# A change to a kernel

A Trainium2 kernel in Tile for eight cores. Each change is traced through the code before it is run; then its result is given, and at the end why.

## The inputs

From the reference program:

~~~python
D_MODEL = 1024
BATCH = 1
SEQ = 512
DEPTH = 2
CHUNK = 64
Q_BLOCK = 128
EPS = 1e-6
GLA_WIDTH = D_MODEL // 2
GLA_HEADS = 4
GLA_DK = GLA_WIDTH // 2 // GLA_HEADS
GLA_DV = GLA_WIDTH // GLA_HEADS
GLA_RANK = 16
GLA_TAU = 16.0
DIFF_WIDTH = D_MODEL - GLA_WIDTH
DIFF_HEADS = 4
DIFF_DH = DIFF_WIDTH // DIFF_HEADS // 2
DIFF_DV = 2 * DIFF_DH
D_FF = ((8 * D_MODEL // 3 + 127) // 128) * 128
CONV_W = 3
IN_SPLITS = (GLA_HEADS * GLA_DK, GLA_HEADS * GLA_DK, GLA_WIDTH, GLA_WIDTH, GLA_RANK,
             2 * DIFF_HEADS * DIFF_DH, 2 * DIFF_HEADS * DIFF_DH, DIFF_HEADS * DIFF_DV)
IN_COLS = sum(IN_SPLITS)
kernel_name = "hybrid_gla_diffattn_convffn_chunk_causal"
_drawn_inputs = setup_float32
def setup_float32(seed: int = 0) -> dict:
    key = jax.random.key(0)
    ks = jax.random.split(key, 20)
    f32 = jnp.float32
    nrm = lambda k, shape, s: jax.random.normal(k, shape, f32) * s
    res_scale = (2 * DEPTH) ** -0.5
    return {
        "x": jax.random.normal(ks[0], (BATCH, SEQ, D_MODEL), f32),
        "norm1_g": 1.0 + nrm(ks[1], (DEPTH, D_MODEL), 0.02),
        "w_in": nrm(ks[2], (DEPTH, D_MODEL, IN_COLS), D_MODEL ** -0.5),
        "gla_w_gk_up": nrm(ks[3], (DEPTH, GLA_RANK, GLA_HEADS * GLA_DK), GLA_RANK ** -0.5),
        "gla_b_gk": nrm(ks[4], (DEPTH, GLA_HEADS * GLA_DK), 0.1),
        "gla_norm_g": 1.0 + nrm(ks[5], (DEPTH, GLA_DV), 0.02),
        "diff_q_norm_g": 1.0 + nrm(ks[6], (DEPTH, DIFF_DH), 0.02),
        "diff_k_norm_g": 1.0 + nrm(ks[7], (DEPTH, DIFF_DH), 0.02),
        "diff_lam_q1": nrm(ks[8], (DEPTH, DIFF_DH), 0.1),
        "diff_lam_k1": nrm(ks[9], (DEPTH, DIFF_DH), 0.1),
        "diff_lam_q2": nrm(ks[10], (DEPTH, DIFF_DH), 0.1),
        "diff_lam_k2": nrm(ks[11], (DEPTH, DIFF_DH), 0.1),
        "diff_sub_g": 1.0 + nrm(ks[12], (DEPTH, DIFF_DV), 0.02),
        "w_out": nrm(ks[13], (DEPTH, D_MODEL, D_MODEL), D_MODEL ** -0.5 * res_scale),
        "norm2_g": 1.0 + nrm(ks[14], (DEPTH, D_MODEL), 0.02),
        "ffn_w_up": nrm(ks[15], (DEPTH, D_MODEL, 2 * D_FF), D_MODEL ** -0.5),
        "ffn_conv_w": nrm(ks[16], (DEPTH, CONV_W, 2 * D_FF), CONV_W ** -0.5),
        "ffn_conv_b": nrm(ks[17], (DEPTH, 2 * D_FF), 0.02),
        "ffn_w_down": nrm(ks[18], (DEPTH, D_FF, D_MODEL), D_FF ** -0.5 * res_scale),
    }
def setup_float32(seed=0):
    import zlib
    import numpy as np
    out = dict(_drawn_inputs(seed))
    spreads = {}
    factors = {'norm1_g': 3.041,
     'gla_b_gk': 4.268,
     'gla_norm_g': 8.0,
     'diff_q_norm_g': 7.536,
     'diff_k_norm_g': 7.431,
     'diff_lam_q1': 4.458,
     'diff_lam_q2': 3.177,
     'diff_lam_k2': 4.015,
     'diff_sub_g': 21.966,
     'norm2_g': 4.877,
     'ffn_conv_b': 4.993}
    for name, (base, spread) in spreads.items():
        noise = np.random.default_rng([zlib.crc32(name.encode()), seed]).standard_normal(out[name].shape)
        drawn = base * np.exp(spread * noise) if base else spread * noise
        out[name] = __import__('jax').numpy.asarray(drawn.astype(out[name].dtype))
    for name, factor in factors.items():
        out[name] = (out[name] * factor).astype(out[name].dtype)
    return out
def setup_inputs():
    return {k: jnp.asarray(v).astype(jnp.bfloat16) for k, v in setup_float32(0).items()}
~~~

## The kernel

This version passes the check below. Parts that the changes do not touch are left out, as marked.

~~~python
import math
import numpy as np
import concourse.bass as bass
from concourse import mybir
from concourse.masks import make_identity
BF = mybir.dt.bfloat16
F16 = mybir.dt.float16
F32 = mybir.dt.float32
F32R = mybir.dt.float32r
OP = mybir.AluOpType
AF = mybir.ActivationFunctionType
AX = mybir.AxisListType
CORES = ("core_a", "core_b", "hbm")
XS = 16.0
EPS = 1e-6
NEG = -1e30
T = 256
NB = (8, 8, 6)
def input_shard_spec():
    return {
        "x": (None, None, CORES),
        "norm1_g": (None, CORES),
        "norm2_g": (None, CORES),
        "w_out": (None, None, CORES),
        "ffn_w_down": (None, None, CORES),
    }
def kernel(tc, ins, outs):
    nc = tc.nc
    out = outs[0]
    pid = nc.partition_id()
# ... lines 31 to 33 left out
    with ExitStack() as st:
        const = st.enter_context(tc.sbuf_pool(name="const", bufs=1))
        wts = st.enter_context(tc.sbuf_pool(name="wts", bufs=1))
        rx = st.enter_context(tc.sbuf_pool(name="rx", bufs=1))
        wk = st.enter_context(tc.sbuf_pool(name="wk", bufs=2))
# ... lines 39 to 42 left out
        def psA(shape, dt=F32):
            return pA.tile(shape, dt, name="psA", tag="A")
        def psB(shape, dt=F32):
            return pB.tile(shape, dt, name="psB", tag="B")
        K = tc.keep_in_program_order
        xin = const.tile([128, 4, 128], BF, name="xin")
        nc.sync.dma_start(out=xin[:], in_=ins["x"][0].rearrange("(p t) f -> p t f", t=4))
        rowsA = const.tile([4, 128], BF, name="rowsA")
        nc.scalar.dma_start(out=rowsA[0:2, :], in_=ins["norm1_g"][:, :])
        nc.scalar.dma_start(out=rowsA[2:4, :], in_=ins["norm2_g"][:, :])
        w0 = wts.tile([128, 8, 400], BF, name="win0")
        nc.scalar.dma_start(out=w0[:, :, 256:272], in_=ins["w_in"][0][:, 1536:1552].rearrange("(k p) n -> p k n", p=128))
        lamv = const.tile([1, 4, 128], BF, name="lamv")
# ... lines 56 to 65 left out
        c32 = const.tile([128, 130], F32, name="c32")
        wsrc = const.tile([128, 512], BF, name="wsrc")
        nc.vector.memset(wsrc[:], 1.0)
        idb = const.tile([128, 128], BF, name="idb")
        make_identity(nc, idb[:])
        def warm(n):
            pw = psB([128, 512])
            for _ in range(n):
                K(nc.tensor.matmul(pw[:], wsrc[:, 0:128], wsrc[:], start=True, stop=True))
        def dep(later, earlier, sync=False):
            tc.add_manual_dep(later.ins, earlier.ins.name, mybir.DependencyInfo(
                mybir.DependencyClass.Sync if sync else mybir.DependencyClass.NoSync,
                mybir.DependencyReason.DATA), reason="order")
        def load_win(l, after=None):
            w = w0 if l == 0 else wts.tile([128, 8, 400], BF, name=f"win{l}")
# ... lines 81 to 94 left out
        def load_rest(l, after):
            wu = wts.tile([128, 8, 704], BF, name=f"wu{l}")
# ... lines 97 to 102 left out
            wo = wts.tile([128, 8, 128], BF, name=f"wo{l}")
# ... lines 104 to 106 left out
            for i in range(3):
                t = wts.tile([128, NB[i], 128], BF, name=f"wd{l}{i}")
# ... lines 109 to 116 left out
        rowsB = const.tile([8, 128], BF, name="rowsB")
        rowsC = const.tile([16, 352], BF, name="rowsC")
        wgk = const.tile([17, 2, 64], BF, name="wgk")
        def load_small():
            nc.sync.dma_start(out=rowsB[0:2, :], in_=ins["gla_norm_g"][:, :])
            nc.sync.dma_start(out=rowsB[2:4, :], in_=ins["diff_sub_g"][:, :])
            for r, nm in ((4, "diff_q_norm_g"), (6, "diff_k_norm_g")):
                nc.sync.dma_start(out=rowsB[r:r + 2, :].rearrange("p (j d) -> p j d", j=2),
                                  in_=ins[nm][:, :].unsqueeze(1).to_broadcast([2, 2, 64]))
            nc.sync.dma_start(out=c32[:], in_=ctab[:, :])
            nc.sync.dma_start(out=wgk[0:16, :, :],
# ... lines 128 to 131 left out
            cbv = ins["ffn_conv_b"][:, :].rearrange("l (h n) -> (l h) n", h=2)
            nc.sync.dma_start(out=rowsC[0:12, :], in_=cwv[:, bass.ds(pid * 352, 352)])
            nc.sync.dma_start(out=rowsC[12:16, :], in_=cbv[:, bass.ds(pid * 352, 352)])
        eps = const.tile([128, 1], F32, name="eps")
        nc.vector.memset(eps[:], EPS)
        ln16 = const.tile([128, 1], F32, name="ln16")
        nc.vector.memset(ln16[:], math.log(XS))
        zero = const.tile([128, 1], F32, name="zero")
        nc.vector.memset(zero[:], 0.0)
        one = const.tile([128, 1], F32, name="one")
        nc.vector.memset(one[:], 1.0)
        onesq = wsrc[:, 0:128]
        onesb = wsrc[:, 0:1]
        ones8 = const.tile([8, 128], F32, name="ones8")
        nc.vector.memset(ones8[:], 1.0)
        ones8r = const.tile([8, 128], F32R, name="ones8r")
        nc.vector.tensor_copy(ones8r[:], ones8[:])
        dum = const.tile([1, 8], F32, name="dum")
        id32t = const.tile([128, 128], F32, name="id32")
        nc.gpsimd.tensor_copy(id32t[:], idb[:])
        id32 = id32t[:]
        id16t = const.tile([128, 128], F16, name="id16")
        nc.gpsimd.tensor_copy(id16t[:], idb[:])
        id16 = id16t[:]
        cst16 = const.tile([128, 130], F16, name="cst16")
        tri = cst16[:, 0:128]
        ind = cst16[:, 128:130]
        mrow = const.tile([128, 128], BF, name="mrow")
        nc.gpsimd.memset(mrow[:], 0.0)
        nc.gpsimd.memset(mrow[:, 0:64], NEG)
        lowT = [const.tile([17, T], F16, name=f"lowT{f}") for f in range(2)]
        for f in range(2):
            nc.gpsimd.memset(lowT[f][:], 1.0)
        zS = const.tile([64, 128], F32, name="zS")
        nc.gpsimd.memset(zS[:], 0.0)
        urs = [[const.tile([128, 2 + 512], F16, name=f"ur{hv}{i}") for i in range(3)] for hv in range(2)]
        for hv in range(2):
            for i in range(3):
                nc.gpsimd.memset(urs[hv][i][:, 0:2], 0.0)
        colA = const.tile([128, 4], F32, name="colA")
        g1 = [colA[:, l:l + 1] for l in range(2)]
        g2 = [colA[:, 2 + l:3 + l] for l in range(2)]
        linit = [0.8 - 0.6 * math.exp(-0.3 * l) for l in range(2)]
        colB = const.tile([128, 56], F32, name="colB")
        gqk = const.tile([128, 2], F32, name="gqk")
        subg = const.tile([128, 2], F32, name="subg")
        nlam = const.tile([128, 2], F32, name="nlam")
        glag = [colB[:, l:l + 1] for l in range(2)]
        def prep_rows():
            pt = psB([128, 8], BF)
            K(nc.tensor.transpose(pt[:], rowsB[:], idb[0:8, 0:8]))
            return pt
        def prep_cols(pt):
            K(nc.vector.tensor_copy(colB[:, 0:8], pt[:]))
        def prep_diff():
            K(nc.vector.tensor_tensor(out=gqk[:], in0=colB[:, 4:6], in1=colB[:, 6:8], op=OP.mult))
            K(nc.vector.tensor_scalar(out=gqk[:], in0=gqk[:], scalar1=0.125, scalar2=None, op0=OP.mult))
            for l in range(2):
                K(nc.vector.tensor_scalar(out=subg[:, l:l + 1], in0=colB[:, 2 + l:3 + l], scalar1=1.0 - linit[l],
                                          scalar2=None, op0=OP.mult))
        def prep_conv():
            pt = psB([128, 48], BF)
            for i in range(3):
                n = 16 * NB[i]
                K(nc.tensor.transpose(pt[0:n, 16 * i:16 + 16 * i], rowsC[:, 128 * i:128 * i + n], idb[0:16, 0:16]))
            nc.vector.tensor_copy(colB[:, 8:40], pt[:, 0:32])
            nc.vector.tensor_copy(colB[0:96, 40:56], pt[0:96, 32:48])
        lp = const.tile([1, 2, 128], F32, name="lp")
        le = const.tile([1, 4], F32, name="le")
        nl1 = const.tile([1, 2], F32, name="nl1")
        def prep_lam_early(gate):
            for k in range(2):
                dep(nc.vector.tensor_tensor(out=lp[:, k, :], in0=lamv[:, 2 * k, :], in1=lamv[:, 2 * k + 1, :],
                                            op=OP.mult), gate)
            ls = const.tile([1, 4], F32, name="ls")
            nc.vector.tensor_reduce(out=ls[:], in_=lp[:].rearrange("p k (l d) -> p (k l) d", l=2), axis=AX.X, op=OP.add)
            nc.scalar.activation(out=le[:], in_=ls[:], func=AF.Exp)
            for l in range(2):
                nc.vector.tensor_scalar(out=nl1[:, l:l + 1], in0=le[:, 2 + l:3 + l], scalar1=le[:, l:l + 1],
                                        scalar2=-linit[l], op0=OP.subtract, op1=OP.add)
        def prep_lam():
            pt = psB([128, 2])
            K(nc.tensor.matmul(pt[:], ones8[0:1, :], nl1[:], start=True, stop=True))
            K(nc.vector.tensor_copy(nlam[:], pt[:]))
        def conv_cols(l, hv, i):
            base = 8 + 16 * i
            c = [colB[:, base + l * 6 + j * 2 + hv:base + l * 6 + j * 2 + hv + 1] for j in range(3)]
            return c, colB[:, base + 12 + l * 2 + hv:base + 12 + l * 2 + hv + 1]
        hT = [[rx.tile([128, 8, T], F16, name=f"hT{e}_{f}") for f in range(2)] for e in range(2)] * 2
        ssg = [[rx.tile([8, T], F32R, name=f"ssg{e}_{f}") for f in range(2)] for e in range(4)]
        oT = [[rx.tile([128, 8, T], F16, name=f"oT{f}") for f in range(2)]] * 2
        aT = [[[rx.tile([128, NB[i], T], F16, name=f"aT{f}_{i}") for i in range(3)] for f in range(2)]] * 2
        fin = [rx.tile([128, 2, 8, 128], BF, name=f"fin{f}") for f in range(2)]
# ... lines 225 to 228 left out
        NS = 8 + 8 + 4 + 12 + 4
        cc = st.enter_context(tc.collective(replica_groups=[list(range(8))], shared_outs=every, sems=NS))
        semi = iter(range(NS))
        def gather(dst, src, pat):
            s = cc.sems[next(semi)]
            sz = dict(a=16) if "(a b)" in pat else None
            inc = cc.remote_dma_broadcast_einops(dst, src, remote_sem=s, repeat=pat, sizes=sz)
            trig = cc.last_trigger
            cc.wait_inc(s, inc, acquire=[dst])
            return trig
        xT = [wk.tile([128, T], F32, name=f"xT{f}") for f in range(2)]
        sscopy = []
        def send_ss(e, f, sq):
            ps = psB([1, T])
            K(nc.tensor.matmul(ps[:], onesb, sq[:], start=True, stop=True))
            ss = wk.tile([1, T], F32R, name="ss")
            sscopy.append(nc.vector.tensor_copy(ss[:], ps[:]))
            return gather(ssg[e][f][:], ss[:], "R p f -> S (R p) f")
        def square(x):
            sq = wk.tile([128, T], BF, name="sq")
            nc.scalar.activation(out=sq[:], in_=x[:], func=AF.Square)
            return sq
# ... lines 251 to 258 left out
        for f in range(2):
            nc.vector.tensor_copy(xT[f][:].rearrange("p (q t) -> p t q", t=4), pt[:, :, 64 * f:64 * f + 64])
            xg = wk.tile([128, T], F16, name="xg")
# ... lines 262 to 269 left out
        prep_lam_early(sscopy[-1])
        def rstd(dst, src, n, bias=None):
            nc.scalar.activation(out=dst, in_=src, func=AF.Ln, scale=1.0 / n, bias=eps[0:dst.shape[0], :])
            return nc.scalar.activation(out=dst, in_=dst, func=AF.Exp, scale=-0.5,
                                 bias=(bias if bias is not None else zero)[0:dst.shape[0], :])
        def psres(f):
            ps = psA([128, T])
            K(nc.tensor.matmul(ps[:], id32, xT[f][:], start=True, stop=False))
            return ps
        def residual(e, f, ps, gcol):
            xg = wk.tile([128, T], F16, name="xg")
            nc.vector.tensor_scalar(out=xg[:], in0=ps[:], scalar1=gcol, scalar2=None, op0=OP.mult)
            gather(hT[e][f][:], xg[:], "R p f -> S p R f")
            sq = square(ps)
            xn = wk.tile([128, T], F32, name=f"xT{f}")
            nc.vector.tensor_copy(xn[:], ps[:])
            xT[f] = xn
            return sq
        lastsilu = None
        for l in range(2):
            e1, e2 = 2 * l, 2 * l + 1
            w = win[l]
            if l == 0:
                rest[0] = load_rest(0, gate)
            if l == 0:
                win[1] = load_win(1, gate)
            pre = nc.scalar.preload_act_table_set("natural_log_exp_and_others")
            if lastsilu is not None:
                dep(pre, lastsilu)
            opay = [wk.tile([128, T], F16, name=f"opay{f}") for f in range(2)]
            rs = [wk.tile([128, 2], F32, name=f"rs{f}") for f in range(2)]
            rl = [wk.tile([128, 2], F32, name=f"rl{f}") for f in range(2)]
            LV = [wk1.tile([128, 2, 144], F16, name=f"LV{f}") for f in range(2)]
            pps = {}
            ptc = None
            def ptile(t):
                f, tt = t // 2, t % 2
                pps[t] = psA([128, 400])
                for k in range(8):
                    K(nc.tensor.matmul(pps[t][:], hT[e1][f][:, k, tt * 128:tt * 128 + 128], w[:, k, :],
                                       start=k == 0, stop=k == 7))
            def psum_ss(f):
                pss = psB([128, 2, 2])
                for t2 in range(2):
                    K(nc.tensor.matmul(pss[:, t2, :], ssg[e1][f][:, t2 * 128:t2 * 128 + 128], ones8r[:, 0:2],
                                       start=True, stop=True))
                return pss
            def rs_act(f, pss):
                a_ = K(nc.scalar.activation(out=rl[f][:], in_=pss[:, :, 0], func=AF.Ln, scale=1.0 / 1024, bias=eps[:]))
                K(nc.scalar.activation(out=rs[f][:], in_=rl[f][:], func=AF.Exp, scale=-0.5, bias=ln16[:]))
                return a_
            def head():
                ptile(0)
                dep(rs_act(0, psum_ss(0)), pre)
                ptile(1)
            if l == 1:
                gate = send_ss(2, 1, sqn[1])
                rest[1] = load_rest(1, gate)
            wo, wu, wd = rest[l]
            with tc.If(pid < 4) as arm:
                A32 = [wk1.tile([128, 2, 256], F32, name=f"A32{f}") for f in range(2)]
                rc = [wk1.tile([128, 2, 128], F32, name=f"rc{f}") for f in range(2)]
                q16 = [wk1.tile([128, 2, 64], F16, name=f"q16{f}") for f in range(2)]
                qT = [wk1.tile([64, 2, 128], F16, name=f"qT{f}") for f in range(2)]
                az = [wk1.tile([128, 128], F32, name=f"az{f}") for f in range(2)]
                la = [wk1.tile([128, 128], F16, name=f"la{f}") for f in range(2)]
                es = [wk1.tile([128, 2, 64], F32, name=f"es{f}") for f in range(2)]
                dec = [wk1.tile([64, 4], F32, name=f"dec{f}") for f in range(2)]
                kd = [wk1.tile([128, 2, 64], F16, name=f"kd{f}") for f in range(2)]
                sr = [wk1.tile([128, 2, 128], F32, name=f"sr{f}") for f in range(2)]
                Sall = wk1.tile([64, 8, 128], F32, name="Sall")
                S16s = [wk1.tile([64, 2, 128], F16, name=f"S16{i}") for i in range(4)]
                zp, sfp, tdp, pof, kvc = {}, {}, {}, {}, {}
                def evac(t):
                    f, tt = t // 2, t % 2
                    K(nc.vector.tensor_scalar(out=A32[f][:, tt, :], in0=pps[t][:, 0:256], scalar1=rs[f][:, tt:tt + 1],
                                              scalar2=None, op0=OP.mult))
                    K(nc.scalar.activation(out=LV[f][:, tt, :], in_=pps[t][:, 256:400], func=AF.Copy,
                                           scale=rs[f][:, tt:tt + 1]))
                def pool_rq(f):
                    r_ = nc.gpsimd.tensor_scalar(out=rc[f][:], in0=A32[f][:, :, 128:256], scalar1=-40.0, scalar2=None,
                                                 op0=OP.max)
                    dep(r_, gate)
                    r_ = nc.gpsimd.tensor_scalar(out=q16[f][:], in0=A32[f][:, :, 0:64], scalar1=0.125, scalar2=1.0,
                                                 op0=OP.mult, op1=OP.mult)
                    dep(r_, gate)
                def low(f):
                    pl = psB([16, 2, 128], F16)
                    for tt in range(2):
                        K(nc.tensor.transpose(pl[:, tt, :], LV[f][:, tt, 0:16], id16))
                    K(nc.vector.tensor_copy(lowT[f][0:16, :], pl[:].rearrange("p t c -> p (t c)")))
                def zmm(f):
                    zp[f] = psA([128, 2, 64])
                    for tt in range(2):
                        K(nc.tensor.matmul(zp[f][:, tt, :], lowT[f][:, tt * 128:tt * 128 + 128], wgk[:, l, :],
                                           start=True, stop=True))
                def qtr(f):
                    pq = psB([64, 2, 128], F16)
                    for tt in range(2):
                        K(nc.tensor.transpose(pq[:, tt, :], q16[f][:, tt, :], id16))
                    K(nc.vector.tensor_copy(qT[f][:], pq[:]))
                def lsig(f):
                    zf = zp[f][:].rearrange("p t d -> p (t d)")
                    K(nc.scalar.activation(out=az[f][:], in_=zf, func=AF.Abs))
                    K(nc.scalar.activation(out=az[f][:], in_=az[f][:], func=AF.Exp, scale=-1.0))
                    K(nc.scalar.activation(out=az[f][:], in_=az[f][:], func=AF.Ln, bias=one[:]))
                    K(nc.vector.scalar_tensor_tensor(out=la[f][:], in0=zf, scalar=0.0, in1=az[f][:], op0=OP.min,
                                                     op1=OP.subtract))
                def cums(f):
                    sfp[f] = psA([128, 128])
                    K(nc.tensor.matmul(sfp[f][:], tri, la[f][:], start=True, stop=True))
                    tdp[f] = psB([64, 4])
                    for tt in range(2):
                        K(nc.tensor.matmul(tdp[f][:, 2 * tt:2 * tt + 2], la[f][:, tt * 64:tt * 64 + 64], ind,
                                           start=True, stop=True))
                    K(nc.scalar.activation(out=es[f][:].rearrange("p t d -> p (t d)"), in_=sfp[f][:], func=AF.Exp))
                    K(nc.scalar.activation(out=dec[f][:], in_=tdp[f][:], func=AF.Exp))
                def kdec(f):
                    K(nc.vector.tensor_tensor(out=kd[f][:], in0=A32[f][:, :, 64:128], in1=es[f][:], op=OP.mult))
                def kvmm(f):
                    kvc[f] = [psA([64, 2, 128]) for c in range(2)]
                    for tt in range(2):
                        for c in range(2):
                            K(nc.tensor.matmul(kvc[f][c][:, tt, :], kd[f][64 * c:64 * c + 64, tt, :],
                                               LV[f][64 * c:64 * c + 64, tt, 16:144], start=True, stop=True))
                    pof[f] = psA([128, 2, 128])
                def r1(f):
                    K(nc.scalar.activation(out=rc[f][:], in_=rc[f][:], func=AF.Exp, scale=-1.0))
                def r2(f):
                    K(nc.scalar.activation(out=rc[f][:], in_=rc[f][:], func=AF.Ln, bias=one[:]))
                    K(nc.scalar.activation(out=rc[f][:], in_=rc[f][:], func=AF.Exp, scale=-1.0))
                    nc.gpsimd.tensor_tensor(out=sr[f][:], in0=rc[f][:], in1=A32[f][:, :, 128:256], op=OP.mult)
                osq = [wk.tile([128, 2, 128], F32, name="osqg") for f in range(2)]
                oss = [wk.tile([128, 2], F32, name="oss") for f in range(2)]
                def step(t):
                    for n in (2 * t, 2 * t + 1):
                        K(nc.vector.scalar_tensor_tensor(out=Sall[:, n, :], in0=zS[:] if n == 0 else Sall[:, n - 1, :],
                                                         scalar=dec[n // 4][:, n % 4:n % 4 + 1],
                                                         in1=kvc[n // 4][n % 2][:, n // 2 % 2, :],
                                                         op0=OP.mult, op1=OP.add))
                    K(nc.scalar.activation(out=S16s[t][:], in_=Sall[:, 2 * t:2 * t + 2, :], func=AF.Copy))
                    for c in range(2):
                        K(nc.tensor.matmul(pof[t // 2][64 * c:64 * c + 64, t % 2, :], qT[t // 2][:, t % 2, 64 * c:64 * c + 64],
                                           S16s[t][:, c, :], start=True, stop=True))
                def fin_a(f):
                    K(nc.scalar.activation(out=osq[f][:], in_=pof[f][:], func=AF.Square))
                def fin_b(f):
                    K(nc.vector.tensor_reduce(out=oss[f][:], in_=osq[f][:], axis=AX.X, op=OP.add))
                    K(nc.scalar.activation(out=oss[f][:], in_=oss[f][:], func=AF.Ln, scale=1.0 / 128, bias=eps[:]))
                    K(nc.scalar.activation(out=oss[f][:], in_=oss[f][:], func=AF.Exp, scale=-0.5, bias=zero[:]))
                def fin_c(f):
                    on = wk.tile([128, 2, 128], F16, name="on")
                    pt = psB([128, 2, 128], F16)
                    for tt in range(2):
                        K(nc.vector.scalar_tensor_tensor(out=on[:, tt, :], in0=pof[f][:, tt, :],
                                                         scalar=oss[f][:, tt:tt + 1], in1=sr[f][:, tt, :],
                                                         op0=OP.mult, op1=OP.mult))
                        K(nc.tensor.transpose(pt[:, tt, :], on[:, tt, :], id16))
                    K(nc.vector.tensor_scalar(out=opay[f][:], in0=pt[:].rearrange("p t c -> p (t c)"),
                                              scalar1=glag[l], scalar2=None, op0=OP.mult))
                head()
                evac(0)
                evac(1)
                ptile(2)
                pss1 = psum_ss(1)
                pool_rq(0)
                if l == 0:
                    prep_cols(prep_rows())
                    dep(nc.gpsimd.tensor_copy(cst16[:], c32[:]), gate)
                low(0)
                r1(0)
                ptile(3)
                rs_act(1, pss1)
                qtr(0)
                zmm(0)
                evac(2)
                lsig(0)
                evac(3)
                pool_rq(1)
                cums(0)
                kdec(0)
                low(1)
                r2(0)
                kvmm(0)
                zmm(1)
                qtr(1)
                lsig(1)
                step(0)
                cums(1)
                kdec(1)
                step(1)
                fin_a(0)
                kvmm(1)
                r1(1)
                fin_b(0)
                step(2)
                r2(1)
                step(3)
                fin_c(0)
                fin_a(1)
                fin_b(1)
                fin_c(1)
            with arm.Else():
                qT32 = [wk1.tile([128, 128], F32, name=f"qT32{t}") for t in range(4)]
                kT32 = [wk1.tile([128, 128], F32, name=f"kT32{t}") for t in range(4)]
                lrs = [wk1.tile([128, 2], F32, name=f"lrs{f}") for f in range(2)]
                sqt, s4, qks, pqs = {}, {}, {}, {}
                pof = []
                sv = {}
                def lnrs(f):
                    K(nc.vector.tensor_scalar(out=lrs[f][:], in0=rl[f][:], scalar1=-0.5, scalar2=math.log(XS),
                                              op0=OP.mult, op1=OP.add))
                def sqv(t):
                    f, tt = t // 2, t % 2
                    sqt[t] = wk.tile([128, 4, 64], F32, name="qksq")
                    s4[t] = wk.tile([128, 4], F32, name="s4")
                    K(nc.scalar.activation(out=sqt[t][:].rearrange("p g d -> p (g d)"), in_=pps[t][:, 0:256],
                                           func=AF.Square, scale=rs[f][:, tt:tt + 1]))
                    K(nc.scalar.activation(out=LV[f][:, tt, 16:144], in_=pps[t][:, 272:400], func=AF.Copy,
                                           scale=rs[f][:, tt:tt + 1]))
                    K(nc.vector.tensor_reduce(out=s4[t][:], in_=sqt[t][:], axis=AX.X, op=OP.add))
                def qkm(t):
                    f, tt = t // 2, t % 2
                    K(nc.scalar.activation(out=s4[t][:], in_=s4[t][:], func=AF.Ln, scale=1.0 / 64, bias=eps[:]))
                    K(nc.scalar.activation(out=s4[t][:], in_=s4[t][:], func=AF.Exp, scale=-0.5,
                                           bias=lrs[f][:, tt:tt + 1]))
                    qks[t] = wk.tile([128, 2, 128], F32, name="qk")
                    K(nc.vector.tensor_tensor(out=qks[t][:].rearrange("p c (j d) -> p (c j) d", d=64),
                                              in0=pps[t][:, 0:256].rearrange("p (g d) -> p g d", d=64),
                                              in1=s4[t][:].unsqueeze(2).to_broadcast([128, 4, 64]), op=OP.mult))
                def trans(t):
                    pqs[t] = psB([128, 2, 128])
                    for c in range(2):
                        K(nc.tensor.transpose(pqs[t][:, c, :], qks[t][:, c, :], id32))
                def copies(t):
                    K(nc.scalar.activation(out=qT32[t][:], in_=pqs[t][:, 0, :], func=AF.Copy, scale=gqk[:, l:l + 1]))
                    K(nc.vector.tensor_copy(kT32[t][:], pqs[t][:, 1, :]))
                pt_ = [[wk1.tile([128, (i + 1) * 128], F16, name=f"p{i}{j}") for j in range(2)] for i in range(4)]
                lsum = [wk1.tile([128, 2], F32, name=f"lsum{i}") for i in range(4)]
                nm = [[wk1.tile([128, 1], F32, name=f"nm{i}{j}") for j in range(2)] for i in range(4)]
                dd = [[wk1.tile([128, 128], F16, name=f"d{i}{j}") for j in range(2)] for i in range(4)]
                ats = [wk1.tile([128, (i + 1) * 128], F16, name=f"at{i}") for i in range(3)]
                at3 = [wk1.tile([128, 256], F16, name=f"at3{c}") for c in range(2)]
                ro = [wk.tile([128, T], F32, name="ro") for f in range(2)]
                def scores(i):
                    n = (i + 1) * 128
                    sv[i] = [psA([128, n])[:] for j in range(2)]
                    js = [slice(64 * j, 64 * j + 64) for j in range(2)]
                    for kb in range(i):
                        for j in range(2):
                            K(nc.tensor.matmul(sv[i][j][:, kb * 128:kb * 128 + 128], qT32[i][js[j], :],
                                               kT32[kb][js[j], :], start=True, stop=True))
                    for j in range(2):
                        K(nc.tensor.matmul(sv[i][j][:, n - 128:n - 64], qT32[i][js[j], :], kT32[i][js[j], 0:64],
                                           start=True, stop=True))
                    for j in range(2):
                        K(nc.tensor.matmul(sv[i][j][:, n - 64:n], qT32[i][js[j], :], kT32[i][js[j], 64:128],
                                           start=True, stop=False))
                    for j in range(2):
                        K(nc.tensor.matmul(sv[i][j][:, n - 64:n], mrow[64 * j:64 * j + 1, :],
                                           wsrc[64 * j:64 * j + 1, 0:64], start=False, stop=True))
                def rowmax(i):
                    for j in range(2):
                        K(nc.vector.tensor_reduce(out=nm[i][j][:], in_=sv[i][j], axis=AX.X, op=OP.max, negate=True))
                def expo(i):
                    for j in range(2):
                        K(nc.scalar.activation(out=pt_[i][j][:], in_=sv[i][j], func=AF.Exp, bias=nm[i][j][:],
                                               accum_out=lsum[i][:, j:j + 1]))
                def diags(i):
                    K(nc.vector.reciprocal(out=lsum[i][:], in_=lsum[i][:]))
                    if i < 3:
                        nc.gpsimd.tensor_scalar(out=dd[i][0][:], in0=id16, scalar1=lsum[i][:, 0:1], scalar2=1.0,
                                                op0=OP.mult, op1=OP.mult)
                    else:
                        K(nc.vector.tensor_scalar(out=dd[i][0][:], in0=id16, scalar1=lsum[i][:, 0:1], scalar2=None,
                                                  op0=OP.mult))
                    K(nc.vector.tensor_scalar(out=dd[i][1][:], in0=id16, scalar1=lsum[i][:, 1:2],
                                              scalar2=nlam[:, l:l + 1], op0=OP.mult, op1=OP.mult))
                pas = {}
                def mix(i):
                    pas[i] = [psA([128, 256]) for c in range(2)] if i == 3 else [psA([128, 512])]
                    for kb in range(i + 1):
                        pa, c = (pas[i][kb // 2], kb % 2) if i == 3 else (pas[i][0], kb)
                        for j in range(2):
                            K(nc.tensor.matmul(pa[:, c * 128:c * 128 + 128], pt_[i][j][:, kb * 128:kb * 128 + 128],
                                               dd[i][j][:], start=j == 0, stop=j == 1))
                def evac(i):
                    if i < 3:
                        K(nc.scalar.activation(out=ats[i][:], in_=pas[i][0][:, 0:(i + 1) * 128], func=AF.Copy))
                    else:
                        K(nc.vector.tensor_copy(at3[0][:], pas[3][0][:]))
                        K(nc.scalar.activation(out=at3[1][:], in_=pas[3][1][:], func=AF.Copy))
                def av(i):
                    for kb in range(i + 1):
                        a = at3[kb // 2][:, kb % 2 * 128:kb % 2 * 128 + 128] if i == 3 else \
                            ats[i][:, kb * 128:kb * 128 + 128]
                        K(nc.tensor.matmul(pof[i // 2][:, i % 2, :], LV[kb // 2][:, kb % 2, 16:144], a, start=kb == 0, stop=kb == i))
                osq = [wk.tile([128, T], BF, name="osq") for f in range(2)]
                def fin_a(f):
                    K(nc.scalar.activation(out=osq[f][:], in_=pof[f][:].rearrange("p t c -> p (t c)"), func=AF.Square))
                    pr = psA([128, T])
                    K(nc.tensor.matmul(pr[:], onesq, osq[f][:], start=True, stop=True))
                    return pr
                def fin_b(f, pr):
                    K(nc.scalar.activation(out=ro[f][:], in_=pr[:], func=AF.Ln, scale=1.0 / 128, bias=eps[:]))
                    K(nc.scalar.activation(out=ro[f][:], in_=ro[f][:], func=AF.Exp, scale=-0.5, bias=zero[:]))
                    K(nc.vector.scalar_tensor_tensor(out=opay[f][:], in0=pof[f][:].rearrange("p t c -> p (t c)"), scalar=subg[:, l:l + 1],
                                                     in1=ro[f][:], op0=OP.mult, op1=OP.mult))
                head()
                lnrs(0)
                sqv(0)
                qkm(0)
                sqv(1)
                qkm(1)
                ptile(2)
                pss1 = psum_ss(1)
                if l == 0:
                    prep_cols(prep_rows())
                    prep_diff()
                trans(0)
                copies(0)
                trans(1)
                rs_act(1, pss1)
                lnrs(1)
                ptile(3)
                sqv(2)
                copies(1)
                scores(0)
                qkm(2)
                sqv(3)
                trans(2)
                rowmax(0)
                scores(1)
                qkm(3)
                copies(2)
                trans(3)
                expo(0)
                copies(3)
                if l == 0:
                    prep_lam()
                rowmax(1)
                pof += [psB([128, 2, 128]) for f in range(2)]
                scores(2)
                expo(1)
                diags(0)
                rowmax(2)
                mix(0)
                scores(3)
                evac(0)
                expo(2)
                diags(1)
                av(0)
                mix(1)
                rowmax(3)
                evac(1)
                av(1)
                expo(3)
                diags(2)
                mix(2)
                pr0 = fin_a(0)
                evac(2)
                diags(3)
                av(2)
                mix(3)
                fin_b(0, pr0)
                evac(3)
                av(3)
                fin_b(1, fin_a(1))
            for f in range(2):
                gather(oT[l][f][:], opay[f][:], "R (a b) f -> S (R a) b f")
            def wout(f, ps):
                for k in range(8):
                    K(nc.tensor.matmul(ps[:], wo[:, k, :], oT[l][f][:, k, :], start=False, stop=k == 7))
                return residual(e2, f, ps, g2[l])
            pr = psres(0)
            sq0 = wout(0, pr)
            pr = psres(1)
            send_ss(e2, 0, sq0)
            if l == 0:
                prep_conv()
            sq1 = wout(1, pr)
            warm(3)
            ur = [[urs[hv][i] for i in range(3)] for hv in range(2)]
            rsbs = [None, None]
            def rstd_x2(f):
                ps = psB([128, T])
                K(nc.tensor.matmul(ps[:], ones8r[:], ssg[e2][f][:], start=True, stop=True))
                rsb = wk.tile([128, T], F32, name=f"rsb{f}")
                r = rstd(rsb[:], ps[:], 1024, ln16)
                rsbs[f] = rsb
                return r
            lastr = None
            for f in range(2):
                for i in range(3):
                    M = 16 * NB[i]
                    pss = []
                    for hv in range(2):
                        ps = psA([128, T])
                        for k in range(8):
                            K(nc.tensor.matmul(ps[0:M, :], wu[:, k, hv * 352 + 128 * i:hv * 352 + 128 * i + M],
                                               hT[e2][f][:, k, :], start=k == 0, stop=k == 7))
                        pss.append(ps)
                        if f == 0 and i == 0 and hv == 0:
                            send_ss(e2, 1, sq1)
                            rstd_x2(0)
                    if f == 0 and i == 0:
                        lastr = rstd_x2(1)
                    ys = []
                    for hv in range(2):
                        ps = pss[hv]
                        u = ur[hv][i]
                        b0 = 2 + f * T
                        cw, cb = conv_cols(l, hv, i)
                        nc.vector.tensor_tensor(out=u[0:M, b0:b0 + T], in0=ps[0:M, :], in1=rsbs[f][0:M, :], op=OP.mult)
                        y = wf.tile([128, T], F16, name=f"y{hv}")
                        nc.scalar.activation(out=y[0:M, :], in_=u[0:M, b0:b0 + T], func=AF.Identity, scale=cw[2][0:M],
                                             bias=cb[0:M])
                        t1 = wf.tile([128, T], F16, name=f"t1{hv}")
                        nc.scalar.activation(out=t1[0:M, :], in_=u[0:M, b0 - 1:b0 - 1 + T], func=AF.Copy,
                                             scale=cw[1][0:M])
                        y2 = wf.tile([128, T], F16, name=f"y2{hv}")
                        nc.vector.tensor_scalar(out=y2[0:M, :], in0=u[0:M, b0 - 2:b0 - 2 + T], scalar1=cw[0][0:M],
                                                scalar2=None, op0=OP.mult)
                        nc.vector.tensor_tensor(out=y2[0:M, :], in0=y2[0:M, :], in1=y[0:M, :], op=OP.add)
                        nc.vector.tensor_tensor(out=y2[0:M, :], in0=y2[0:M, :], in1=t1[0:M, :], op=OP.add)
                        if hv == 0:
                            sg = wf.tile([128, T], F16, name="sg")
                            lastsilu = nc.scalar.activation(out=sg[0:M, :], in_=y2[0:M, :], func=AF.Silu)
                            dep(lastsilu, lastr)
                            ys.append(sg)
                        else:
                            ys.append(y2)
                    ap = wk.tile([128, T], F16, name=f"ap{i}")
                    nc.vector.tensor_tensor(out=ap[0:M, :], in0=ys[0][0:M, :], in1=ys[1][0:M, :], op=OP.mult)
                    gather(aT[l][f][i][:], ap[0:M, :], "R (a b) f -> S (R a) b f")
            if l == 0:
                sqn = [None, None]
                for f in range(2):
                    ps = psres(f)
                    for t in range(22):
                        i, b = (t // 8, t % 8)
                        if f == 1 and t == 16:
                            send_ss(2, 0, sqn[0])
                        K(nc.tensor.matmul(ps[:], wd[i][:, b, :], aT[l][f][i][:, b, :], start=False, stop=t == 21))
                    sqn[f] = residual(2, f, ps, g1[1])
            else:
                def down(f, tt, ps, ks):
                    for t in ks:
                        i, b = (t // 8, t % 8)
                        K(nc.tensor.matmul(ps[:], aT[l][f][i][:, b, tt * 128:tt * 128 + 128], wd[i][:, b, :],
                                           start=False, stop=t == 21))
                def store(f, tt, ps):
                    fo = wf.tile([128, 128], BF, name="fo")
                    nc.vector.tensor_copy(fo[:], ps[:])
                    gather(fin[f][:, tt, :, :], fo[:], "R p f -> S p R f")
                    t0 = f * T + tt * 128
                    nc.sync.dma_start(out=out[0, t0:t0 + 128, :], in_=fin[f][:, tt, :, :].rearrange("p r c -> p (r c)"))
# ... lines 727 to 741 left out
~~~

## The check

Each version is built for the chip and then run in the instruction-level simulator with its race detector on. The run must end, and the outputs must be finite and agree with the reference within bounds. A version can fail by a data race, a semaphore race, a deadlock, NaN or inf, wrong values, a read of memory that it has not written, or a refusal by the build. The simulator fills memory that was never written with NaN and refuses most reads of bytes that still belong to an earlier tile. Tile gives a tile its slot at its first write; tiles of one tag take their slots in the order in which the code first writes them, while other ready work may be reordered; a deadlock over slots is found when the kernel is built.

## Change 1, to the kernel above

~~~diff
--- before.py
+++ after.py
@@ -146,7 +146,12 @@
         nc.vector.memset(ones8[:], 1.0)
         ones8r = const.tile([8, 128], F32R, name="ones8r")
         nc.vector.tensor_copy(ones8r[:], ones8[:])
-        dum = const.tile([1, 8], F32, name="dum")
+        mhalf = const.tile([128, 1], F32, name="mhalf")
+        nc.vector.memset(mhalf[:], -0.5)
+        on32 = const.tile([128, 128], F32, name="on32")
+        nc.vector.memset(on32[:], 1.0)
+        on32r = const.tile([128, 128], F32R, name="on32r")
+        nc.vector.tensor_copy(on32r[:], on32[:])
         id32t = const.tile([128, 128], F32, name="id32")
         nc.gpsimd.tensor_copy(id32t[:], idb[:])
         id32 = id32t[:]
@@ -308,10 +313,10 @@
                 for k in range(8):
                     K(nc.tensor.matmul(pps[t][:], hT[e1][f][:, k, tt * 128:tt * 128 + 128], w[:, k, :],
                                        start=k == 0, stop=k == 7))
-            def psum_ss(f):
+            def psum_ss(f, e):
                 pss = psB([128, 2, 2])
                 for t2 in range(2):
-                    K(nc.tensor.matmul(pss[:, t2, :], ssg[e1][f][:, t2 * 128:t2 * 128 + 128], ones8r[:, 0:2],
+                    K(nc.tensor.matmul(pss[:, t2, :], ssg[e][f][:, t2 * 128:t2 * 128 + 128], ones8r[:, 0:2],
                                        start=True, stop=True))
                 return pss
             def rs_act(f, pss):
@@ -320,7 +325,7 @@
                 return a_
             def head():
                 ptile(0)
-                dep(rs_act(0, psum_ss(0)), pre)
+                dep(rs_act(0, psum_ss(0, e1)), pre)
                 ptile(1)
             if l == 1:
                 gate = send_ss(2, 1, sqn[1])
@@ -347,11 +352,11 @@
                     K(nc.scalar.activation(out=LV[f][:, tt, :], in_=pps[t][:, 256:400], func=AF.Copy,
                                            scale=rs[f][:, tt:tt + 1]))
                 def pool_rq(f):
+                    r_ = nc.gpsimd.tensor_scalar(out=q16[f][:], in0=A32[f][:, :, 0:64], scalar1=0.125, scalar2=1.0,
+                                                 op0=OP.mult, op1=OP.mult)
+                    dep(r_, gate)
                     r_ = nc.gpsimd.tensor_scalar(out=rc[f][:], in0=A32[f][:, :, 128:256], scalar1=-40.0, scalar2=None,
                                                  op0=OP.max)
-                    dep(r_, gate)
-                    r_ = nc.gpsimd.tensor_scalar(out=q16[f][:], in0=A32[f][:, :, 0:64], scalar1=0.125, scalar2=1.0,
-                                                 op0=OP.mult, op1=OP.mult)
                     dep(r_, gate)
                 def low(f):
                     pl = psB([16, 2, 128], F16)
@@ -431,42 +436,42 @@
                 evac(0)
                 evac(1)
                 ptile(2)
-                pss1 = psum_ss(1)
+                pss1 = psum_ss(1, e1)
                 pool_rq(0)
                 if l == 0:
                     prep_cols(prep_rows())
                     dep(nc.gpsimd.tensor_copy(cst16[:], c32[:]), gate)
                 low(0)
-                r1(0)
-                ptile(3)
-                rs_act(1, pss1)
                 qtr(0)
                 zmm(0)
+                rs_act(1, pss1)
+                ptile(3)
+                lsig(0)
                 evac(2)
-                lsig(0)
+                cums(0)
+                kdec(0)
                 evac(3)
                 pool_rq(1)
-                cums(0)
-                kdec(0)
+                kvmm(0)
+                r1(0)
                 low(1)
-                r2(0)
-                kvmm(0)
                 zmm(1)
+                step(0)
                 qtr(1)
                 lsig(1)
-                step(0)
+                step(1)
                 cums(1)
                 kdec(1)
-                step(1)
+                r2(0)
                 fin_a(0)
                 kvmm(1)
-                r1(1)
                 fin_b(0)
                 step(2)
+                r1(1)
+                fin_c(0)
+                step(3)
+                fin_a(1)
                 r2(1)
-                step(3)
-                fin_c(0)
-                fin_a(1)
                 fin_b(1)
                 fin_c(1)
             with arm.Else():
@@ -582,73 +587,74 @@
                 sqv(1)
                 qkm(1)
                 ptile(2)
-                pss1 = psum_ss(1)
+                pss1 = psum_ss(1, e1)
                 if l == 0:
                     prep_cols(prep_rows())
                     prep_diff()
                 trans(0)
                 copies(0)
                 trans(1)
+                copies(1)
                 rs_act(1, pss1)
                 lnrs(1)
                 ptile(3)
+                scores(0)
                 sqv(2)
-                copies(1)
-                scores(0)
+                rowmax(0)
+                expo(0)
+                scores(1)
                 qkm(2)
-                sqv(3)
-                trans(2)
-                rowmax(0)
-                scores(1)
-                qkm(3)
-                copies(2)
-                trans(3)
-                expo(0)
-                copies(3)
                 if l == 0:
                     prep_lam()
+                diags(0)
                 rowmax(1)
-                pof += [psB([128, 2, 128]) for f in range(2)]
+                expo(1)
+                trans(2)
+                copies(2)
+                sqv(3)
+                mix(0)
+                evac(0)
+                qkm(3)
+                diags(1)
+                mix(1)
+                evac(1)
+                trans(3)
+                copies(3)
+                pof.append(psB([128, 2, 128]))
+                av(0)
+                av(1)
+                pr0 = fin_a(0)
                 scores(2)
-                expo(1)
-                diags(0)
+                fin_b(0, pr0)
+                scores(3)
                 rowmax(2)
-                mix(0)
-                scores(3)
-                evac(0)
                 expo(2)
-                diags(1)
-                av(0)
-                mix(1)
                 rowmax(3)
-                evac(1)
-                av(1)
+                diags(2)
                 expo(3)
-                diags(2)
                 mix(2)
-                pr0 = fin_a(0)
                 evac(2)
                 diags(3)
-                av(2)
                 mix(3)
-                fin_b(0, pr0)
                 evac(3)
-                av(3)
-                fin_b(1, fin_a(1))
-            for f in range(2):
-                gather(oT[l][f][:], opay[f][:], "R (a b) f -> S (R a) b f")
+            gather(oT[l][0][:], opay[0][:], "R (a b) f -> S (R a) b f")
+            if l == 0:
+                prep_conv()
             def wout(f, ps):
                 for k in range(8):
                     K(nc.tensor.matmul(ps[:], wo[:, k, :], oT[l][f][:, k, :], start=False, stop=k == 7))
                 return residual(e2, f, ps, g2[l])
             pr = psres(0)
             sq0 = wout(0, pr)
+            with tc.If(pid >= 4):
+                pof.append(psB([128, 2, 128]))
+                av(2)
+                av(3)
+            send_ss(e2, 0, sq0)
             pr = psres(1)
-            send_ss(e2, 0, sq0)
-            if l == 0:
-                prep_conv()
-            sq1 = wout(1, pr)
-            warm(3)
+            with tc.If(pid >= 4):
+                fin_b(1, fin_a(1))
+            gather(oT[l][1][:], opay[1][:], "R (a b) f -> S (R a) b f")
             ur = [[urs[hv][i] for i in range(3)] for hv in range(2)]
             rsbs = [None, None]
             def rstd_x2(f):
@@ -658,7 +664,25 @@
                 r = rstd(rsb[:], ps[:], 1024, ln16)
                 rsbs[f] = rsb
                 return r
-            lastr = None
+            def rstd_pow(f, trig):
+                pss = psum_ss(f, e2)
+                v = wk.tile([128, 2], F32, name="rsv")
+                nc.vector.tensor_scalar(out=v[:], in0=pss[:, :, 0], scalar1=1.0 / (1024 * XS * XS),
+                                        scalar2=EPS / (XS * XS), op0=OP.mult, op1=OP.add)
+                r = wk.tile([128, 2], F32, name="rsr")
+                dep(nc.gpsimd.tensor_tensor(out=r[:], in0=v[:], in1=mhalf[:].to_broadcast([128, 2]), op=OP.pow), trig)
+                return r
+            def rstd_bcast(f, r):
+                ps = psB([128, T])
+                for t in range(2):
+                    dg = wk.tile([128, 128], F32R, name=f"rdg{t}")
+                    nc.vector.tensor_scalar(out=dg[:], in0=id32, scalar1=r[:, t:t + 1], scalar2=None, op0=OP.mult)
+                    K(nc.tensor.matmul(ps[:, t * 128:t * 128 + 128], on32r[:], dg[:], start=True, stop=True))
+                rsb = wk.tile([128, T], F32, name=f"rsb{f}")
+                nc.vector.tensor_copy(rsb[:], ps[:])
+                rsbs[f] = rsb
+            trigs = []
+            lastr = rstd_x2(0)
             for f in range(2):
                 for i in range(3):
                     M = 16 * NB[i]
@@ -669,11 +693,12 @@
                             K(nc.tensor.matmul(ps[0:M, :], wu[:, k, hv * 352 + 128 * i:hv * 352 + 128 * i + M],
                                                hT[e2][f][:, k, :], start=k == 0, stop=k == 7))
                         pss.append(ps)
-                        if f == 0 and i == 0 and hv == 0:
-                            send_ss(e2, 1, sq1)
-                            rstd_x2(0)
+                    if f == 1 and i == 0:
+                        rstd_bcast(1, rpow)
                     if f == 0 and i == 0:
-                        lastr = rstd_x2(1)
+                        sq1 = wout(1, pr)
+                    if f == 0 and i == 1:
+                        send_ss(e2, 1, sq1)
                     ys = []
                     for hv in range(2):
                         ps = pss[hv]
@@ -701,7 +726,10 @@
                             ys.append(y2)
                     ap = wk.tile([128, T], F16, name=f"ap{i}")
                     nc.vector.tensor_tensor(out=ap[0:M, :], in0=ys[0][0:M, :], in1=ys[1][0:M, :], op=OP.mult)
-                    gather(aT[l][f][i][:], ap[0:M, :], "R (a b) f -> S (R a) b f")
+                    trig = gather(aT[l][f][i][:], ap[0:M, :], "R (a b) f -> S (R a) b f")
+                    trigs.append(trig)
+                    if f == 0 and i == 2:
+                        rpow = rstd_pow(1, trigs[1])
             if l == 0:
                 sqn = [None, None]
                 for f in range(2):
~~~

### Trace

1. The hunks, in order.
 - Constants: `dum` goes; `mhalf` [128,1], `on32` and `on32r` [128,128] arrive.
 - `psum_ss` takes `e`; `head` and both arms pass `e1`.
 - `pool_rq`: the q16 op now precedes the rc op.
 - GLA arm (pid < 4): call order changes (tags A, B).
 - Attention arm: call order changes; `pof` becomes one psB tile in the arm and a second one later.
 - After the arms: the oT gather is split; `prep_conv` moves up; `av(2)`, `av(3)`, `fin_a(1)`, `fin_b(1)` move into two `tc.If(pid >= 4)` blocks; `warm(3)` goes.
 - `rstd_pow`, `rstd_bcast`, `trigs` are new; `rstd_x2(0)` moves before the FFN loop.
 - FFN loop: `wout(1, pr)` after f=0,i=0 matmuls, `send_ss(e2, 1, sq1)` at i=1, `rstd_pow` after i=2, `rstd_bcast` at f=1,i=0.

2. Constants. `mhalf` and `on32` are filled by `nc.vector.memset`; `on32r` by a `tensor_copy` of `on32`, the form already used for `ones8r`. No printed line uses `dum`. SBUF grows by roughly 1 KiB in const and 2 KiB in wk (`rdg0`, `rdg1`, two slots each) plus small tiles; the total cannot be formed.

3. GLA arm, writers before readers. `low(0)`, `qtr(0)`, `zmm(0)` need LV[0] from evac(0), evac(1) and q16[0] from `pool_rq(0)`: all earlier. Can `rs_act(1, pss1)`, now after three psB users, block them? It reads only pss1, and ACT's earlier work is evac(1); nothing there waits for the later PE work. evac(2) needs pps[2] and rs[1], both earlier. `cums(0)` reads `tri`, written at l=0 by the copy into cst16 before `low(0)`.

4. Same arm, later half. `step(0)` reads dec[0], kvc[0], qT[0]: cums(0), kvmm(0), qtr(0) precede it. `fin_c(0)` needs sr[0], written in r2(0) earlier; `fin_c(1)` follows r2(1), which follows r1(1).
 Tag A first writes run pps0, pps1, pps2, zp0, pps3, sfp0, kvc0 pair, zp1, pof0, sfp1, kvc1 pair, pof1. pof[0] is created in kvmm(0) but first written in step(0), after zmm(1). At sfp1 the live set is the kvc0 pair, pof0 and zp1 at most; step(1) then retires the pair before kvmm(1). No reader of a held slot stands behind the slot's next taker.

5. Attention arm. scores(0) needs qT32[0], kT32[0]; scores(1) needs index 1, from copies(1). scores(2) and scores(3) follow copies(2), copies(3). sqv(2) uses rs[1], made by rs_act(1); qkm(2) uses lrs[1]. diags(0) uses nlam, written by `prep_lam()` just before. diags(3) precedes mix(3).
 Tag A: pps2, pps3 and the sv0 pair make four; expo(0) frees sv0 before scores(1). Later, sv2 and sv3 make four, with pr0 released by fin_b(0) between them. The old order held sv2, pas0 and sv3 together, which is five. Pressure falls.

6. pof[0] comes after copies(3) in the traced order, so in that order it overlaps no pqs tile. In the arm only one accumulator is held, where two were.

7. Does the late `pof` index the right tile? `pof = []` in the Else trace rebinds the GLA dict; `pof.append` runs once in the arm and once in the first If, so `pof[i // 2]` gives 0 for av(0), av(1) and 1 for av(2), av(3). `av`, `fin_a`, `fin_b` were last defined by the Else trace, so the attention versions run. For l=1 all are rebuilt.

8. Data crossing into the Ifs: ats[2] and at3 come from evac(2), evac(3) in the same pid ≥ 4 arm; LV from sqv(0..3). `pof[1]` is written in the first If and read in the second under the same condition. opay[1] is written by fin_c(1) when pid < 4 and by fin_b(1) when pid ≥ 4; the gather of `opay[1]` follows both. Every core reaches both gathers, so no peer is left waiting. Between the Ifs send_ss takes a second psB tile beside pof[1]: two live, and the old arm held two pof tiles.

9. `pr = psres(1)` stays open, with start=True, until `wout(1, pr)` after two FFN tiles. Can another start=True clear its bits? The Trainium skill's PSUM page says that clearing covers the 2 KiB bank on the quadrants written, and two live Tile tiles never share a bank. fin_a(1)'s psA tile and the pss pair are other tiles, so the sum survives. Live A tiles: pr and two ps.

10. Semaphores: per layer 2 oT, 2 hT, 2 ssg and 6 aT gathers before; the same calls remain, only moved, so `NS` still fits. hT[e2][1] is gathered in wout(1) at f=0,i=0, before f=1 reads it. ssg[e2][1] is gathered at i=1, before `psum_ss(1, e2)` at i=2.

11. Values of the new rstd. v = ss/(1024·256) + EPS/256; v^-0.5 = 16·(ss/1024 + EPS)^-0.5, equal to exp(-0.5·ln(...) + ln16). `psum_ss` puts tokens on partitions: pss[p, t2] is token t2·128+p. dg = id32 · r[:, t], and ones.T @ dg gives r[j] in column j on all 128 partitions, columns t·128 to t·128+127. Both halves are written before the copy to rsb1. Each half is a single matmul with start=True, so the second clears bits, not the first's data.

12. Legality. `rstd_pow` reads PSUM on VectorE with one PSUM input; the GpSimd op reads v and mhalf, both SBUF, so the no-PSUM rule holds. The Trainium skill does not say whether `OP.pow` is taken by a GpSimd tensor_tensor; that remains a build risk. In `dep(..., trig)` `trigs[1]` exists: at i=2 three entries have been appended.

13. `rsbs[1]` is set by `rstd_bcast(1, rpow)` at f=1,i=0 before the first multiply by `rsbs[f]`; `rsbs[0]` before the loop. `lastr` is now the f=0 Exp, and no FFN Ln or Exp remains after it, so Silu ordering costs no correctness. Conv columns: `prep_conv` still precedes the FFN.

14. Weighing. No certain fault appears. The riskiest new access is the read of pof[1], ats and at3 across separate conditionals, closed by the identical condition `pid >= 4` and the list append; next is the GpSimd pow, which step 12 leaves open. The forecast is a pass.

Verdict before the run: it passes the check (chance of passing: 73 in 100).

### Result

The version passed the check.

## Why change 1 passed

A near version read memory that it had not written, or went out of bounds:

~~~text
concourse.bass_interp.WorkerFailure: Worker process crashed during simulation: 5 (exit code 1), 6 (exit code 1), 7 (exit code 1), 8 (exit code 1)
Worker 5 raised RuntimeError: Attempt to read data for sbuf tensor nlam_201 (id: 42) accessed memory that's uninitialized
(The other workers' errors are in this exception's `raised`, and on stderr.)
~~~

From that version to this one:

~~~diff
--- before.py
+++ after.py
@@ -605,4 +605,6 @@
                 scores(1)
                 qkm(2)
+                if l == 0:
+                    prep_lam()
                 diags(0)
                 rowmax(1)
@@ -610,6 +612,4 @@
                 trans(2)
                 copies(2)
-                if l == 0:
-                    prep_lam()
                 sqv(3)
                 mix(0)
@@ -672,4 +672,6 @@
                 r = wk.tile([128, 2], F32, name="rsr")
                 dep(nc.gpsimd.tensor_tensor(out=r[:], in0=v[:], in1=mhalf[:].to_broadcast([128, 2]), op=OP.pow), trig)
+                return r
+            def rstd_bcast(f, r):
                 ps = psB([128, T])
                 for t in range(2):
@@ -680,4 +682,5 @@
                 nc.vector.tensor_copy(rsb[:], ps[:])
                 rsbs[f] = rsb
+            trigs = []
             lastr = rstd_x2(0)
             for f in range(2):
@@ -691,4 +694,6 @@
                                                hT[e2][f][:, k, :], start=k == 0, stop=k == 7))
                         pss.append(ps)
+                    if f == 1 and i == 0:
+                        rstd_bcast(1, rpow)
                     if f == 0 and i == 0:
                         sq1 = wout(1, pr)
@@ -723,6 +728,7 @@
                     nc.vector.tensor_tensor(out=ap[0:M, :], in0=ys[0][0:M, :], in1=ys[1][0:M, :], op=OP.mult)
                     trig = gather(aT[l][f][i][:], ap[0:M, :], "R (a b) f -> S (R a) b f")
+                    trigs.append(trig)
                     if f == 0 and i == 2:
-                        rstd_pow(1, trig)
+                        rpow = rstd_pow(1, trigs[1])
             if l == 0:
                 sqn = [None, None]
~~~

The place most easily broken is the attention arm's reordering around `nlam`. `diags(0)` reads it as `scalar2=nlam[:, l:l + 1]`; the only printed writer is `K(nc.vector.tensor_copy(nlam[:], pt[:]))` in `prep_lam`. The passing version traces `prep_lam()` under `if l == 0:` directly before `diags(0)`, so the copy is the earlier access and the later read depends on it. At l=1 the const tile still holds both columns.

In the near version the same call stood after `copies(2)`, behind `diags(0)`. No write preceded that read, so no dependency could make the read wait. The other lines that differ split `rstd_pow` and change the trigger passed to it from `trig` to `trigs[1]`; they do not touch `nlam`. The message lists workers 5 to 8 as crashed and prints worker 5's error, which names `nlam_201` as uninitialized. That fits the arm taken when `pid < 4` is false; the GLA arm never reads `nlam`. The message does not name the instruction; the only printed reader of `nlam` is the `scalar2` operand in `diags`, and of its calls only `diags(0)` stood ahead of `prep_lam()`. The deciding rule, that bytes must be written before they are read, comes from the message and the stated check; the trace order comes from the code.

The kernel before the change was protected too: it ran `prep_lam()` after `copies(3)` and well before `diags(0)`.

The split accumulator also holds: `pof[1]` is written and read under the same `pid >= 4`.

The trace in hindsight. Step 5 decided it: "diags(0) uses nlam, written by `prep_lam()` just before". Step 4 is false in "step(1) then retires the pair": `step(1)` precedes `cums(1)`, so the last readers of the kvc0 pair are issued before sfp1. Step 10 undercounts with "per layer 2 oT, 2 hT, 2 ssg and 6 aT": `NS` is 8+8+4+12+4 = 36, or, with the `e1` and `e2` buffers both counted to their layer, 4 hT, 4 ssg, 2 oT and 6 aT per layer plus 4 for `fin`. Its conclusion stands, since the change only moves calls. The slot closings in steps 4 to 6 rest on pool sizes in left-out lines. The pass settles the doubt in step 12: the build takes the GpSimd `OP.pow`. A run on a chip: not run.

To carry over. When a reordering pulls a consumer earlier, find every writer of each constant it reads, here the one of `nlam`, and check that each is still traced before the first read in the arm that uses it.
